# A change to a kernel

A Trainium2 kernel in raw Bass. Each change is traced through the code before it is run; then its result is given, and at the end why.

## The inputs

From the reference program:

~~~python
D_MODEL = 1024
BATCH = 1
SEQ = 1024
DEPTH = 1
DEC_BATCH = 1
DEC_SEQ = 32
PAST_LEN = 128
CHUNK = 64
Q_BLOCK = 128
T_BLOCK = 256
N_MEM = 256
EPS = 1e-6
NEG_INF = -1e30
MLA_HEADS = 8
MLA_Q_LORA = 384
MLA_KV_LORA = 256
MLA_NOPE = 64
MLA_ROPE = 32
MLA_V = 64
ROPE_THETA = 10000.0
MLA_SCALE = (MLA_NOPE + MLA_ROPE) ** -0.5
DIFF_HEADS = 8
DIFF_DH = 32
DIFF_V = 2 * DIFF_DH
DIFF_SCALE = DIFF_DH ** -0.5
MEM_HEADS = 4
MEM_DH = 128
MEM_SCALE = MEM_DH ** -0.5
PEER_HEADS = 8
PEER_NKEYS = 128
PEER_EXPERTS = PEER_NKEYS * PEER_NKEYS
PEER_DKEY = 256
PEER_HALF = PEER_DKEY // 2
PEER_TOPK = 16
BR_A = MLA_HEADS * MLA_V
BR_B = DIFF_HEADS * DIFF_V
BR_M = MEM_HEADS * MEM_DH
IN_SIZES = (MLA_Q_LORA, MLA_KV_LORA, MLA_ROPE, DIFF_HEADS * 2 * DIFF_DH, DIFF_HEADS * 2 * DIFF_DH, BR_B, BR_M)
IN_WIDTH = MLA_Q_LORA + MLA_KV_LORA + MLA_ROPE + 3 * DIFF_HEADS * 2 * DIFF_DH + BR_M
kernel_name = "streaming_hybrid_mla_diffattn_peer_step"
~~~

The reference program's inputs, by name, type and shape:

~~~text
x_prompt: float32 [1, 1024, 1024]
x_sample: float32 [1, 32, 1024]
cache_mla_ckv: float32 [1, 1, 128, 256]
cache_mla_krope: float32 [1, 1, 128, 32]
cache_diff_k: float32 [1, 1, 128, 8, 64]
cache_diff_v: float32 [1, 1, 128, 8, 64]
cache_mem_k: float32 [1, 1, 256, 4, 128]
cache_mem_v: float32 [1, 1, 256, 4, 128]
mem_prompt: float32 [1, 256, 1024]
norm_mix: float32 [1, 1024]
w_in: float32 [1, 1024, 2720]
mla_q_norm: float32 [1, 384]
w_uq: float32 [1, 384, 768]
mla_kv_norm: float32 [1, 256]
w_uk: float32 [1, 256, 512]
w_uv: float32 [1, 256, 512]
diff_lq1: float32 [1, 32]
diff_lk1: float32 [1, 32]
diff_lq2: float32 [1, 32]
diff_lk2: float32 [1, 32]
diff_subln: float32 [1, 64]
norm_mem: float32 [1, 1024]
w_mem_kv: float32 [1, 1024, 1024]
w_br_a: float32 [1, 512, 1024]
w_br_b: float32 [1, 512, 1024]
w_br_m: float32 [1, 512, 1024]
w_gate: float32 [1, 1024, 3072]
b_gate: float32 [1, 3072]
w_o: float32 [1, 1024, 1024]
norm_ffn: float32 [1, 1024]
peer_wq: float32 [1, 1024, 2048]
peer_subkeys: float32 [1, 8, 2, 128, 128]
peer_u: float32 [1, 16384, 1024]
peer_v: float32 [1, 16384, 1024]
norm_final: float32 [1024]
~~~

## The kernel

This version passes the check below. Parts that the changes do not touch are left out, as marked.

~~~python
from contextlib import ExitStack
import numpy as np
import concourse.bass as bass
from concourse import mybir
F32 = mybir.dt.float32
I32 = mybir.dt.int32
U32 = mybir.dt.uint32
ALU = mybir.AluOpType
ACT = mybir.ActivationFunctionType
AX = mybir.AxisListType.X
P = 128
D = 1024
DC = D // P
SEQ, DEC, PAST = 1024, 32, 128
# ... lines 15 to 22 left out
HEADS = 8
# ... lines 24 to 26 left out
BR = 512
# ... lines 28 to 33 left out
TOPK = 16
ATOMS = HEADS * TOPK
# ... lines 36 to 39 left out
def until(eng, sem, value, passed):
    eng.wait_ge(sem, value)
    if not isinstance(value, int):
        eng.sem_inc(passed, 1)
# ... lines 44 to 51 left out
    def sb(name, shape, dt=F32):
        return ctx.enter_context(nc.sbuf_tensor(f"{tag}_{name}", shape, dt))
# ... lines 54 to 59 left out
def beside(ex, kind, eng, tile, steps, i, of, half=None):
    if ex:
        groups = len(steps) // TOPK
        q = next(q for q in range(groups) if i < of * (q + 1) // groups)
        first, last = of * q // groups, of * (q + 1) // groups
        share = range(TOPK * (i - first) // (last - first), TOPK * (i - first + 1) // (last - first))
# ... lines 66 to 74 left out
def project_inputs(nc, a, s):
    MMS, TURNS = 10, 11
    with ExitStack() as ctx:
        sb, psum, sem = tools(nc, ctx, "A")
# ... lines 79 to 103 left out
        made, passed = sem("identity"), sem("loop_waits")
# ... lines 105 to 177 left out
        def _(pe):
            def turn(n, bank, blocks, top):
                if not (isinstance(n, int) and n < 2):
                    until(pe, t_copied, n - 1, passed)
                for b, src in enumerate(blocks):
                    last = pe.transpose(ps_t[bank][0:top, b * P:(b + 1) * P], src, ident[:, :])
                last.then_inc(turned, 1)
            def product(n, bank, lhs, w, lo, hi):
                if not (isinstance(n, int) and n < 4):
                    until(pe, m_copied, n - 3, passed)
                for c in range(len(lhs)):
                    last = pe.matmul(ps_m[bank][:, 0:hi - lo], lhs[c], w[:, c, lo:hi], start=(c == 0),
                                     stop=(c == len(lhs) - 1))
                last.then_inc(mm_done, 1)
# ... lines 192 to 240 left out
        def _(act):
            def copy(n, bank, dst, width, top, guard=None):
# ... lines 243 to 245 left out
                act.activation(dst, ps_t[bank][0:top, 0:width], ACT.Copy).then_inc(t_copied, 1)
# ... lines 247 to 278 left out
        def _(dve):
            def evacuate(n, bank, dst, width, scale=None):
                until(dve, mm_done, n + 1, passed)
                src = ps_m[bank][:, 0:width]
# ... lines 283 to 286 left out
            def square(col, src, width):
                dve.tensor_tensor_reduce(out=junk[:, 0:width], in0=src, in1=src, scale=1.0 / width, scalar=EPS,
# ... lines 289 to 371 left out
def cached_and_memory_keys(nc, a, s):
    with ExitStack() as ctx:
        sb, psum, sem = tools(nc, ctx, "B")
# ... lines 375 to 429 left out
        def _(pe):
            count = {"turn": 0, "mm": 0}
            def turn(blocks, top=P):
# ... lines 433 to 435 left out
                for b, src in enumerate(blocks):
                    last = pe.transpose(ps_t[n % 2][0:top, b * P:(b + 1) * P], src, ident[:, :])
                last.then_inc(turned, 1)
                count["turn"] += 1
            def product(lhs, w, lo):
# ... lines 441 to 443 left out
                for c in range(len(lhs)):
                    last = pe.matmul(ps_m[n % 4][:, :], lhs[c], w[:, c, lo:lo + BR], start=(c == 0),
                                     stop=(c == len(lhs) - 1))
                last.then_inc(mm_done, 1)
# ... lines 448 to 476 left out
        def _(act):
# ... lines 478 to 480 left out
            def copy(dst, width, top=P):
                n = count[0]
                act.wait_ge(turned, n + 1)
                src = ps_t[n % 2][0:top, 0:width]
                if len(dst.shape) == 3:
                    src = src.rearrange("p (c n) -> p c n", n=P)
                act.activation(dst, src, ACT.Copy).then_inc(t_copied, 1)
# ... lines 488 to 527 left out
class Span:
    def __init__(self, tiles, groups):
# ... lines 530 to 534 left out
        self.width = self.n // groups
# ... lines 536 to 550 left out
def attention(nc, a, s, span, tag, ex=None):
    BLOCKS = 4
    BANKS = 1 if ex else 2
# ... lines 554 to 560 left out
    WIDTH = {"mla": VD, "diff": VD, "mem": MDH}
    def done(g, per, n):
        return g * per + (per + n + 1)
    with ExitStack() as ctx:
        sb, psum, sem = tools(nc, ctx, tag)
# ... lines 566 to 596 left out
        made, passed = sem("identity"), sem("loop_waits")
# ... lines 598 to 618 left out
        def _(sp):
# ... lines 620 to 629 left out
            def load_values(buf, rows, cache, g, signal):
                cols = bass.ds(g * P, P)
                sp.dma_start(buf[:, 0:span.keys // P, :], tiles(rows[0:span.keys, :])[:, :, cols]).then_inc(signal, 16)
                if span.sample:
                    sp.dma_start(buf[:, KEY_TILES, :], cache[:, cols]).then_inc(signal, 16)
                    sp.dma_start(buf[0:DEC, KEY_TILES + 1, :], rows[SEQ:TOK, cols]).then_inc(signal, 16)
            q_cols = slice(span.lo, span.lo + NT * P)
            def loads(g, t, half):
                for u in range(2):
                    last = max(j[4] for j in jobs if j[0] == "mla" and j[1] == u)
                    until(sp, scored, done(g, SLOTS, last - SLOTS), passed)
# ... lines 641 to 664 left out
        def _(pe):
# ... lines 666 to 672 left out
            def scores(g, i):
# ... lines 674 to 680 left out
                for m in range(2 if kind == "diff" else 1):
                    free_slot(g, slot + m)
                    out = ps_s[(slot + m) % 2]
                    for c in range(0, keys, 512):
# ... lines 685 to 692 left out
                        last = pe.matmul(out[:, c:c + n], lhs, rhs, start=True, stop=True)
                    last.then_inc(scored, 1)
            def bank_free(g, n):
                until(pe, t_copied, done(g, TURNS, n - BANKS if n >= BANKS else -1), passed)
            def turn(g, i):
# ... lines 698 to 702 left out
                for n, c in enumerate(range(0, keys, BLOCKS * P)):
                    bank_free(g, group + n)
                    for b in range(c, min(keys, c + BLOCKS * P), P):
                        w = min(P, keys - b)
                        last = pe.transpose(ps_t[(group + n) % BANKS][0:w, b - c:b - c + P], probs[slot % 2][:, b:b + w], ident[:, :])
                    last.then_inc(turned, 1)
            def weigh(g, i):
# ... lines 710 to 715 left out
                for b in range(blocks):
# ... lines 717 to 722 left out
                    last = pe.matmul(ps_o[i % BANKS][:, 0:WIDTH[kind]], pT[i % 2][0:w, b * P:(b + 1) * P], v,
                                     start=(b == 0), stop=(b == blocks - 1))
                last.then_inc(pv_done, 1)
            def turn_o(g):
                for n, kind in enumerate(("mla", "diff", "mem")):
# ... lines 728 to 731 left out
                    for c in range(O_GROUPS):
                        group = GROUPS + O_GROUPS * n + c
                        bank_free(g, group)
                        for b in range(BLOCKS * c, min(BLOCKS * c + BLOCKS, NT)):
                            last = pe.transpose(ps_t[group % BANKS][:, (b - BLOCKS * c) * P:(b - BLOCKS * c + 1) * P], o[kind][:, b, :], ident[:, :])
                        last.then_inc(turned, 1)
# ... lines 738 to 757 left out
        def _(act):
# ... lines 759 to 766 left out
            def copy(g, i):
                _, _, _, keys, _, group = jobs[i]
                until(act, pv_done, done(g, JOBS, i - 2 if i >= 2 else -1), passed)
                for n, c in enumerate(range(0, keys, BLOCKS * P)):
# ... lines 771 to 773 left out
                    if full:
                        last = act.activation(pT[i % 2][:, c:c + full], bank[:, 0:full], ACT.Copy)
                    if (keys - c) % P and keys - c < BLOCKS * P:
                        w = (keys - c) % P
                        last = act.activation(pT[i % 2][0:w, c + full:c + full + P], bank[0:w, full:full + P], ACT.Copy)
                    last.then_inc(t_copied, 1)
# ... lines 780 to 789 left out
            def pair(g, tile, half):
# ... lines 791 to 801 left out
                for n, kind in enumerate(("mla", "diff", "mem")):
                    for c in range(O_GROUPS):
# ... lines 804 to 806 left out
                        act.activation(oT[kind][:, BLOCKS * c:BLOCKS * c + k, :].rearrange("p t n -> p (t n)"),
                                       ps_t[group % BANKS][:, 0:k * P], ACT.Copy).then_inc(t_copied, 1)
# ... lines 809 to 914 left out
def merge_branches(nc, a, s, mergedT, span, tag, ex=None, tile=None):
    GROUP = span.width
# ... lines 917 to 921 left out
    with ExitStack() as ctx:
        sb, psum, sem = tools(nc, ctx, tag)
# ... lines 924 to 931 left out
        passed = sem("loop_waits")
# ... lines 933 to 967 left out
        def _(pe):
# ... lines 969 to 971 left out
            def blocks(g):
                for n in range(UNITS):
# ... lines 974 to 981 left out
                    for c in range(4):
                        last = pe.matmul(ps_b[n % 2][:, 0:GROUP], w_br[par][:, b, c, :], oT[:, 4 * b + c, tok], start=(c == 0), stop=(c == 3))
                    last.then_inc(projected, 1)
# ... lines 985 to 1018 left out
def project_out(nc, a, s, mergedT, h2T, span, tag, ex=None, tile=None, heads=None):
    rows, NT = span.rows, len(span.tiles)
    with ExitStack() as ctx:
        sb, psum, sem = tools(nc, ctx, tag)
# ... lines 1023 to 1064 left out
        def _(pe):
            def project(t):
# ... lines 1067 to 1069 left out
                for i in range(2):
                    for c in range(DC):
                        last = pe.matmul(ps_o[t % 2][0:r, 512 * i:512 * i + 512], mergedT[:, c, t * P:t * P + r],
                                         w_o[:, c, 512 * i:512 * i + 512], start=(c == 0), stop=(c == DC - 1))
                last.then_inc(projected, 1)
# ... lines 1075 to 1077 left out
            for t in range(NT):
# ... lines 1079 to 1082 left out
                for i in range(2):
                    if t or i >= 2:
                        pe.wait_ge(t_copied, 2 * t + i - 1)
                    for b in range(4):
                        c = 4 * i + b
                        last = pe.transpose(ps_t[i][:, b * P:b * P + r], h2[t % 2][0:r, c * P:(c + 1) * P], ident[0:r, 0:r])
                    last.then_inc(turned, 1)
                beside(ex, "pe", pe, tile, steps, t, NT)
        @block.scalar
        def _(act):
# ... lines 1093 to 1095 left out
            for t in range(NT):
                take_root(t)
                r = rows[t]
                for i in range(2):
                    act.wait_ge(turned, 2 * t + i + 1)
                    act.activation(h2T[:, 4 * i:4 * i + 4, t * P:t * P + r],
                                   ps_t[i][:, :].rearrange("p (c n) -> p c n", n=P)[:, :, 0:r], ACT.Copy).then_inc(t_copied, 1)
# ... lines 1103 to 1124 left out
def score_experts(nc, a, s, h2T, span, tag, ex=None, tile=None, heads=None):
    rows, NT, GROUP = span.rows, len(span.tiles), span.width
# ... lines 1127 to 1132 left out
    with ExitStack() as ctx:
        sb, psum, sem = tools(nc, ctx, tag)
# ... lines 1135 to 1140 left out
        passed = sem("loop_waits")
# ... lines 1142 to 1159 left out
        @block.sync
        def _(sp):
            def load_weights(g, par):
                w = a["peer_wq"].rearrange("(c p) n -> p c n", p=P)
                sp.dma_start(w_q[par][:, :, :], w[:, :, bass.ds(g * (2 * QUERY) + par * QUERY, QUERY)]).then_inc(w_ready[par], 16)
                sp.dma_start(skT[par][:, :, :], s["skT"].rearrange("b d n -> d b n")[:, bass.ds(g * 4 + 2 * par, 2), :]).then_inc(w_ready[par], 16)
            def head_pair(g):
                for par in range(2):
                    until(sp, scored, done(g, SCORES, (par + 1) * NT - 1 - SCORES), passed)
                    load_weights(g, par)
            loop(sp, head_pair)
        @block.gpsimd
        def _(pool):
            if ex:
                ex.pool_tile(pool, tile, heads)
        @block.tensor
        def _(pe):
            pe.sem_inc(scored, SCORES)
            def head_pair(g):
                for par in range(2):
                    until(pe, w_ready[par], g * 32 + 32, passed)
                    for i in range(HALF):
                        n, j, t = par * HALF + i, i // span.groups, i % span.groups
                        until(pe, q_copied, done(g, SETS, n - 2), passed)
                        for c in range(DC):
                            last = pe.matmul(ps_q[n % 2][:, 0:GROUP], w_q[par][:, c, j * P:(j + 1) * P],
                                             h2T[:, c, t * GROUP:(t + 1) * GROUP], start=(c == 0), stop=(c == DC - 1))
                        last.then_inc(queried, 1)
                        experts_beside("pe", pe, g, n)
                    until(pe, q_copied, done(g, SETS, par * HALF + HALF - 1), passed)
                    for t in range(NT):
                        n = par * NT + t
                        until(pe, s_copied, done(g, SCORES, n - 2), passed)
                        for j in range(2):
                            last = pe.matmul(ps_s[n % 2][0:rows[t], j * P:(j + 1) * P], qT[par][:, j, t * P:t * P + rows[t]],
                                             skT[par][:, j, :], start=True, stop=True)
                        last.then_inc(scored, 1)
            loop(pe, head_pair)
        @block.scalar
        def _(act):
            act.sem_inc(q_copied, SETS)
            for i in range(2):
                act.sem_inc(sc_out[i], 16 * (1 + span.sample))
            def head_pair(g):
                for par in range(2):
                    until(act, scored, done(g, SCORES, (par + 1) * NT - 1 - SCORES), passed)
                    for i in range(HALF):
                        n, j, t = par * HALF + i, i // span.groups, i % span.groups
                        experts_beside("act_diag", act, g, n)
                        until(act, queried, g * SETS + (n + 1), passed)
                        act.activation(qT[par][:, j, t * GROUP:(t + 1) * GROUP], ps_q[n % 2][:, 0:GROUP], ACT.Copy).then_inc(q_copied, 1)
                        experts_beside("act_rest", act, g, n)
                    until(act, s_copied, done(g, SCORES, (par + 1) * NT - 1), passed)
                    dst = prompt_groups[:, bass.ds(g * 2 + par, 1), first_tile:first_tile + prompt_tiles, :].rearrange("p h t n -> p (h t) n")
                    act.dma_start(dst, sc[par][:, 0:prompt_tiles, :]).then_inc(sc_out[par], 16)
                    if span.sample:
                        row = (g * 2 + par) * DEC + KEY_TILES * HEADS * P
                        act.dma_start(sample_rows[bass.ds(row, DEC), :], sc[par][0:DEC, NT - 1, :]).then_inc(sc_out[par], 16)
            loop(act, head_pair)
            for i in range(2):
                act.wait_ge(sc_out[i], 16 * (1 + span.sample) * (n_iter + 1))
        @block.vector
        def _(dve):
            dve.sem_inc(s_copied, SCORES)
            def head_pair(g):
                for par in range(2):
                    for i in range(HALF):
                        experts_beside("dve", dve, g, par * HALF + i)
                    per = 16 * (1 + span.sample)
                    until(dve, sc_out[par], g * per + per, passed)
                    for t in range(NT):
                        n = par * NT + t
                        until(dve, scored, done(g, SCORES, n), passed)
                        dve.tensor_copy(sc[par][0:rows[t], t, :], ps_s[n % 2][0:rows[t], 0:QUERY]).then_inc(s_copied, 1)
            loop(dve, head_pair)
SLOTS_G = 8
PACK = P // DEC
PROMPT_GROUPS = KEY_TILES * HEADS
GROUPS_ALL = PROMPT_GROUPS + HEADS // PACK
RANK_AHEAD = 3
# ... lines 1240 to 1248 stand in the diff
        sb, psum, sem = tools(nc, ctx, "G")
        self.ident, self.fold = sb("ident", [P, P]), sb("fold", [P, DEC])
        self.h2, self.h2_next = sb("h2", [P, D]), sb("h2_next", [P, D])
        self.x1, self.y, self.acc, self.g_fin = sb("x1", [P, D]), sb("y", [P, D]), sb("acc", [P, D]), sb("g_fin", [P, D])
        self.u_rows = [sb(f"u_rows{i}", [P, D]) for i in range(SLOTS_G)]
        self.v_rows = [sb(f"v_rows{i}", [P, D]) for i in range(SLOTS_G)]
        self.sc = [sb(f"sc{i}", [P, 2, P]) for i in range(2)]
        self.rest = sb("rest", [P, 2, P])
        self.best1, self.pos1 = sb("best1", [P, 2, TOPK]), sb("pos1", [P, 2, TOPK], U32)
        self.pos1f = sb("pos1f", [P, 2, TOPK])
        self.cand = sb("cand", [P, TOPK, TOPK])
        self.cand_rest = sb("cand_rest", [P, TOPK, TOPK])
        self.best, self.sel = sb("best", [P, TOPK]), sb("sel", [P, TOPK], U32)
        self.part, self.partf = sb("part", [P, 2, TOPK], U32), sb("partf", [P, 2, TOPK])
        self.ranks = sb("ranks", [P, TOPK])
        self.hot = sb("hot", [P, 2 * TOPK, TOPK])
        self.key = sb("key", [P, 2, TOPK])
        self.nbest, self.esum, self.einv = sb("nbest", [P, 1]), sb("esum", [P, 1]), sb("einv", [P, 1])
        self.egate = sb("egate", [P, TOPK])
        self.idx = [sb(f"idx{h}", [P, TOPK], I32) for h in range(HEADS)]
        self.gates = [sb(f"gates{h}", [P, TOPK]) for h in range(HEADS)]
# ... lines 1270 to 1276 stand in the diff
        self.made, self.ranks_made, self.fold_made = sem("identity"), sem("ranks_made"), sem("fold_made")
        self.g_in, self.h2_in, self.h2_copied, self.x1_in = sem("g_in"), sem("h2_in"), sem("h2_copied"), sem("x1_in")
        self.sc_in = [sem(f"sc_in{i}") for i in range(2)]
        self.u_in = [sem(f"u_in{i}") for i in range(SLOTS_G)]
        self.v_in = [sem(f"v_in{i}") for i in range(SLOTS_G)]
        self.scores_read, self.ranked = sem("scores_read"), sem("ranked")
        self.gate_max, self.gate_exped = sem("gate_max"), sem("gate_exped")
        self.dotted, self.group_dotted = sem("dotted"), sem("group_dotted")
        self.gelu_done, self.weighted = sem("gelu_done"), sem("weighted")
        self.diag_made, self.weighed, self.added = sem("diag_made"), sem("weighed"), sem("added")
        self.y_taken, self.squares, self.roots = sem("y_taken"), sem("squares"), sem("roots")
        self.y_ready, self.y_out = sem("y_ready"), sem("y_out")
    @staticmethod
    def last_of_run(t):
        return isinstance(t, int) and t + 1 in RUNS.values()
    def follows(self, t, h):
        heads = HEADS // PACK if isinstance(t, int) and t == SAMPLE else HEADS
        return not (self.last_of_run(t) and h == heads - 1)
    def ranks_group(self, t, h):
        if not isinstance(t, int) or t == SAMPLE:
            return not isinstance(t, int)
        end = GROUPS_ALL if t >= len(FIRST.tiles) else len(FIRST.tiles) * HEADS
        return t * HEADS + h + RANK_AHEAD < end
    @staticmethod
    def weighed_at(n, c):
        return n * len(ON_PE) + (len(ON_PE) + ON_PE.index(c) + 1)
    @staticmethod
    def added_at(n, c):
        return n * len(ON_DVE) + (len(ON_DVE) + ON_DVE.index(c) + 1)
    def pool_start(self, pool):
        make_identity(pool, self.ident, self.made)
        pool.iota(self.ranks[:, :], pattern=[[1, TOPK]], base=0, channel_multiplier=0,
                  allow_small_or_imprecise_dtypes=True).then_inc(self.ranks_made, 1)
        pool.dma_start(self.g_fin[:, :], self.a["norm_final"].to_broadcast([P, D])).then_inc(self.g_in, 16)
        self.pool_run(pool, 0)
    def gather(self, pool, buf, table, slot, c, signal):
        pool.indirect_dma_start(out=buf[:, :], out_offset=None, in_=table,
                                in_offset=bass.IndirectOffsetOnAxis(ap=self.idx[slot][:, c:c + 1], axis=0)).then_inc(signal, 16)
    def load_scores(self, pool, m, par):
        if not (isinstance(m, int) and m < 2):
            until(pool, self.scores_read, m - 1, self.passed)
        src = self.s["sc"][m, :, :] if isinstance(m, int) else self.s["sc"][bass.ds(m, 1), :, :].rearrange("g p n -> (g p) n")
        pool.dma_start(self.sc[par][:, :, :].rearrange("p j n -> p (j n)"), src).then_inc(self.sc_in[par], 16)
    def load_h2(self, pool, t):
        rows = self.s["h2"]
        if isinstance(t, int) and t == SAMPLE:
            for q in range(PACK):
                pool.dma_start(self.h2_next[DEC * q:DEC * (q + 1), :], rows[SEQ:TOK, :]).then_inc(self.h2_in, 16)
        else:
            own = slice(t * P, (t + 1) * P) if isinstance(t, int) else bass.ds(t * P, P)
            pool.dma_start(self.h2_next[:, :], rows[own, :]).then_inc(self.h2_in, 16)
    def pool_run(self, pool, t):
        n = t * HEADS
        for i in range(2):
            self.load_scores(pool, n + i, i % 2)
        if t:
            pool.wait_ge(self.h2_copied, t)
        self.load_h2(pool, t)
        pool.wait_ge(self.ranked, n + 1)
        for c in range(TOPK):
            if n or c >= SLOTS_G:
                pool.wait_ge(self.dotted, n * TOPK + c - SLOTS_G + 1)
            self.gather(pool, self.u_rows[c % SLOTS_G], self.a["peer_u"], 0, c, self.u_in[c % SLOTS_G])
        self.load_scores(pool, n + 2, 0)
    def pool_tile(self, pool, t, heads):
        sample = isinstance(t, int) and t == SAMPLE
        for h in heads:
            n = t * HEADS + h
            follow = self.follows(t, h)
            if self.ranks_group(t, h):
                self.load_scores(pool, n + RANK_AHEAD, (h + 1) % 2)
            if follow:
                until(pool, self.ranked, n + 2, self.passed)
            for c in range(TOPK):
                k = c % SLOTS_G
                count, signal = (self.added_at, self.added) if c in ON_DVE else (self.weighed_at, self.weighed)
                last_use = count(n, c - SLOTS_G) if c >= SLOTS_G else count(n - 1, c + SLOTS_G)
                until(pool, signal, last_use, self.passed)
                self.gather(pool, self.v_rows[k], self.a["peer_v"], h % HEADS, c, self.v_in[k])
                if follow:
# ... lines 1357 to 1460 left out
            self.dot(dve, n, 0, c)
        self.weigh(dve, n, 0, 0)
        for piece in range(4):
            self.rank(dve, n + 2, 0, 2, piece)
        self.gate(dve, n + 2, 2)
    def weigh(self, dve, m, par, slot):
        until(dve, self.gelu_done, m + 1, self.passed)
        until(dve, self.diag_made, (m + 1) * len(ON_PE), self.passed)
        dve.drain()
        dve.tensor_tensor(self.weights[par][:, :], self.gelus[par][:, :], self.gates[slot][:, :], ALU.mult).then_inc(self.weighted, 1)
    def dve_step(self, dve, t, h, c):
        n, par = t * HEADS + h, h % 2
        if self.ranks_group(t, h) and c % 3 == 2 and c < 12:
            if c == 2:
                until(dve, self.weighed, (n + 1) * len(ON_PE), self.passed)
            self.rank(dve, n + RANK_AHEAD, (h + 1) % 2, (h + RANK_AHEAD) % HEADS, c // 3)
        if self.follows(t, h):
            if h == HEADS - 1 and c == 0:
                self.copy_h2(dve, t + 1)
            self.dot(dve, n + 1, (h + 1) % 2, c)
        if c in ON_DVE:
            k = c % SLOTS_G
            until(dve, self.v_in[k], n * 32 + (c // SLOTS_G * 16 + 16), self.passed)
            dve.drain()
            weight = self.weights[par][:, c:c + 1]
            if h == 0 and c == ON_DVE[0]:
                dve.tensor_scalar(self.acc[:, :], self.v_rows[k][:, :], weight, None, ALU.mult).then_inc(self.added, 1)
            else:
                dve.scalar_tensor_tensor(out=self.acc[:, :], in0=self.v_rows[k][:, :], scalar=weight, in1=self.acc[:, :],
                                         op0=ALU.mult, op1=ALU.add).then_inc(self.added, 1)
        if c == TOPK - 1 and self.follows(t, h):
            self.weigh(dve, n + 1, (h + 1) % 2, (h + 1) % HEADS)
        if c == TOPK - 1 and self.ranks_group(t, h):
            self.gate(dve, n + RANK_AHEAD, (h + RANK_AHEAD) % HEADS)
    def dve_finish(self, dve, t):
        sample = isinstance(t, int) and t == SAMPLE
        r = DEC if sample else P
        x1, y = self.x1, self.y
        if sample:
            dve.wait_ge(self.weighed, (GROUPS_ALL + 1) * len(ON_PE) + 1)
        else:
            until(dve, self.weighed, self.weighed_at(t * HEADS + (HEADS - 1), ON_PE[-1]), self.passed)
        until(dve, self.x1_in, t * 16 + 16, self.passed)
        dve.tensor_tensor(x1[0:r, :], self.ps_y[0:r, :], x1[0:r, :], ALU.add).then_inc(self.y_taken, 1)
        dve.drain()
        if not sample:
            dve.tensor_tensor(x1[:, :], x1[:, :], self.acc[:, :], ALU.add)
            dve.drain()
        until(dve, self.y_out, t * 16 + 16, self.passed)
        dve.tensor_tensor_reduce(out=y[0:r, :], in0=x1[0:r, :], in1=x1[0:r, :], scale=1.0 / D, scalar=EPS,
                                 op0=ALU.mult, op1=ALU.add, accum_out=self.ms[0:r, :])
        dve.drain().then_inc(self.squares, 1)
        until(dve, self.roots, t + 1, self.passed)
        dve.reciprocal(self.rs[0:r, :], self.root[0:r, :])
        dve.drain()
        dve.scalar_tensor_tensor(out=y[0:r, :], in0=x1[0:r, :], scalar=self.rs[0:r, 0:1], in1=self.g_fin[0:r, :],
                                 op0=ALU.mult, op1=ALU.mult).then_inc(self.y_ready, 1)
    def gate_exp(self, act, m):
        until(act, self.gate_max, m + 1, self.passed)
        act.activation(self.egate[:, :], self.best[:, :], ACT.Exp, bias=self.nbest[:, 0:1], accum_out=self.esum[:, 0:1]).then_inc(self.gate_exped, 1)
    def gelu(self, act, m, par):
        until(act, self.group_dotted, m + 1, self.passed)
        act.activation(self.gelus[par][:, :], self.dots[par][:, :], ACT.Gelu).then_inc(self.gelu_done, 1)
    def act_start(self, act):
        act.wait_ge(self.made, 2)
        act.sem_inc(self.diag_made, 2 * len(ON_PE))
        self.act_run(act, 0)
    def act_run(self, act, t):
        n = t * HEADS
        self.gate_exp(act, n)
        self.gate_exp(act, n + 1)
        self.gelu(act, n, 0)
        self.gate_exp(act, n + 2)
    def act_diag(self, act, t, h, c):
        n = t * HEADS + h
        if c in ON_PE:
            i = ON_PE.index(c)
            sample = isinstance(t, int) and t == SAMPLE
            matrix, width = (self.fold, DEC) if sample else (self.ident, P)
            if i == 0:
# ... lines 1541 to 1548 stand in the diff
        if c == 10 and self.ranks_group(t, h):
            self.gate_exp(act, n + RANK_AHEAD)
        if c == TOPK - 1 and self.follows(t, h):
            self.gelu(act, n + 1, (h + 1) % 2)
    def act_finish(self, act, t):
        r = DEC if isinstance(t, int) and t == SAMPLE else P
        until(act, self.squares, t + 1, self.passed)
        act.activation(self.root[0:r, :], self.ms[0:r, :], ACT.Sqrt).then_inc(self.roots, 1)
    def pe_start(self, pe):
        pe.sem_inc(self.weighed, len(ON_PE))
    def pe_step(self, pe, t, h, c):
        if c not in ON_PE:
            return
        n, k, i = t * HEADS + h, c % SLOTS_G, ON_PE.index(c)
        sample = isinstance(t, int) and t == SAMPLE
        r = DEC if sample else P
        if h == 0 and i == 0:
            until(pe, self.y_taken, t + 1, self.passed)
        until(pe, self.v_in[k], n * 32 + (c // SLOTS_G * 16 + 16), self.passed)
# ... lines 1568 to 1574 stand in the diff
        if isinstance(t, int) and t == SAMPLE:
            pe.wait_ge(self.added, self.added_at(GROUPS_ALL - 1, ON_DVE[-1]))
            for half in range(2):
                cols = slice(512 * half, 512 * (half + 1))
                last = pe.matmul(self.ps_y[0:DEC, cols], self.fold[:, :], self.acc[:, cols], start=False, stop=True)
            last.then_inc(self.weighed, 1)
    def atom(self, kind, eng, t, k):
        parts = {"pe": (self.pe_step, self.pe_finish), "dve": (self.dve_step, self.dve_finish),
                 "act": (self.act_diag, self.act_rest, self.act_finish),
                 "act_diag": (self.act_diag,), "act_rest": (self.act_rest, self.act_finish)}[kind]
        last = k == (TOPK * HEADS // PACK if isinstance(t, int) and t == SAMPLE else ATOMS) - 1
        for part in parts:
            if part not in (self.pe_finish, self.dve_finish, self.act_finish):
                part(eng, t, k // TOPK, k % TOPK)
            elif last:
                part(eng, t)
    def second_run(self):
        first, loops = len(FIRST.tiles), KEY_TILES - 1 - len(FIRST.tiles)
        with self.nc.Block() as block:
            def tiles(kind, eng):
                with eng.Fori(0, loops) as i:
                    for k in range(ATOMS):
                        self.atom(kind, eng, i + first, k)
                for k in range(ATOMS):
                    self.atom(kind, eng, KEY_TILES - 1, k)
                for k in range(TOPK * HEADS // PACK):
                    self.atom(kind, eng, SAMPLE, k)
            @block.gpsimd
            def _(pool):
                self.pool_run(pool, first)
                with pool.Fori(0, loops) as i:
                    self.pool_tile(pool, i + first, range(HEADS))
                self.pool_tile(pool, KEY_TILES - 1, range(HEADS))
                self.pool_tile(pool, SAMPLE, range(HEADS // PACK))
                pool.wait_ge(self.y_ready, SAMPLE + 2)
                pool.dma_start(self.s["y"][P + SEQ:P + TOK, :], self.y[0:DEC, :]).then_inc(self.y_out, 16)
                pool.wait_ge(self.y_out, 16 * (SAMPLE + 2))
            @block.vector
            def _(dve):
                self.dve_run(dve, first)
                tiles("dve", dve)
            @block.scalar
            def _(act):
                self.act_run(act, first)
                tiles("act", act)
            @block.tensor
            def _(pe):
                tiles("pe", pe)
def build(nc, a, outs):
    s = dict(outs)
    for name, shape in (("hT", (DC, P, ROWS)), ("vm", (KEYS, BR)), ("kT", (HEADS, QK, KEYS)), ("qT", (HEADS, QK, ROWS)),
                        ("dkT", (4, P, KEYS)), ("dqT", (4, P, ROWS)), ("mqT", (MEM_HEADS, P, ROWS)),
                        ("mkT", (2, MEM_HEADS, P, MEM)), ("oT", (3 * BR // P, P, ROWS)), ("skT", (2 * HEADS, P, P)),
                        ("x1", (ROWS, D)), ("h2", (ROWS, D)), ("h2T", (DC, P, ROWS)), ("sc", (66, P, 2 * P))):
        s[name] = nc.dram_tensor(f"scratch_{name}", shape, F32, kind="Internal").ap()
    project_inputs(nc, a, s)
    cached_and_memory_keys(nc, a, s)
    attention(nc, a, s, FIRST, "C1")
    with ExitStack() as ctx:
        mergedT = ctx.enter_context(nc.sbuf_tensor("mergedT1", [P, DC, FIRST.n], F32))
        merge_branches(nc, a, s, mergedT, FIRST, "D1")
        h2T = ctx.enter_context(nc.sbuf_tensor("h2T1", [P, DC, FIRST.n], F32))
        project_out(nc, a, s, mergedT, h2T, FIRST, "E1")
        score_experts(nc, a, s, h2T, FIRST, "F1")
    with ExitStack() as experts_ctx:
        ex = Experts(nc, experts_ctx, a, s)
        attention(nc, a, s, SECOND, "C2", ex)
        with ExitStack() as ctx:
            mergedT = ctx.enter_context(nc.sbuf_tensor("mergedT2", [P, DC, SECOND.n], F32))
            merge_branches(nc, a, s, mergedT, SECOND, "D2", ex, 2)
            h2T = ctx.enter_context(nc.sbuf_tensor("h2T2", [P, DC, SECOND.n], F32))
            project_out(nc, a, s, mergedT, h2T, SECOND, "E2", ex, 3, range(0, 3))
            score_experts(nc, a, s, h2T, SECOND, "F2", ex, 3, range(3, HEADS))
        ex.second_run()
_WEIGHTS = ["norm_mix", "w_in", "mla_q_norm", "w_uq", "mla_kv_norm", "w_uk", "w_uv", "diff_lq1", "diff_lk1",
            "diff_lq2", "diff_lk2", "diff_subln", "norm_mem", "w_mem_kv", "w_br_a", "w_br_b", "w_br_m", "w_gate",
            "b_gate", "w_o", "norm_ffn", "peer_wq", "peer_subkeys", "peer_u", "peer_v", "norm_final",
            "cache_mla_ckv", "cache_mla_krope", "cache_diff_k", "cache_diff_v", "cache_mem_k", "cache_mem_v",
            "mem_prompt"]
def rotary_table():
# ... lines 1655 to 1699 left out
~~~

## The check

Each version is built for the chip and then run in the instruction-level simulator with its race detector on. The run must end, and the outputs must be finite and agree with the reference within bounds. A version can fail by a data race, a semaphore race, a deadlock, NaN or inf, wrong values, a read of memory that it has not written, or a refusal by the build. The simulator fills memory that was never written with NaN and refuses most reads of bytes that still belong to an earlier tile.

## Change 1, to the kernel above

~~~diff
--- before.py
+++ after.py
@@ -1240,9 +1240,10 @@
 SAMPLE = KEY_TILES
 RUNS = {0: len(FIRST.tiles), len(FIRST.tiles): TILES}
 LOWEST = -3.0e38
-DVE_SLOTS = (3, 7)
+DVE_SLOTS = (1, 4, 6)
 ON_DVE = [c for c in range(TOPK) if c % SLOTS_G in DVE_SLOTS]
 ON_PE = [c for c in range(TOPK) if c % SLOTS_G not in DVE_SLOTS]
+DIAGS = next(n for n in (4, 5, 6) if len(ON_PE) % n == 0)
 class Experts:
     def __init__(self, nc, ctx, a, s):
         self.nc, self.a, self.s = nc, a, s
@@ -1270,7 +1271,7 @@
         self.dots = [sb(f"dots{i}", [P, TOPK]) for i in range(2)]
         self.gelus = [sb(f"gelus{i}", [P, TOPK]) for i in range(2)]
         self.weights = [sb(f"weights{i}", [P, TOPK]) for i in range(2)]
-        self.diag = [sb(f"diag{i}", [P, P]) for i in range(4)]
+        self.diag = [sb(f"diag{i}", [P, P]) for i in range(DIAGS)]
         self.ms, self.root, self.rs = sb("ms", [P, 1]), sb("root", [P, 1]), sb("rs", [P, 1])
         self.ps_y = psum("y_sum", [P, D])
         self.passed = sem("loop_waits")
@@ -1541,8 +1542,8 @@
                 until(act, self.weighted, n + 1, self.passed)
                 if sample:
                     act.wait_ge(self.fold_made, 1)
-            until(act, self.weighed, n * len(ON_PE) + (len(ON_PE) + i - 3), self.passed)
-            act.activation(self.diag[i % 4][:, 0:width], matrix[:, 0:width], ACT.Copy,
+            until(act, self.weighed, n * len(ON_PE) + (len(ON_PE) + i + 1 - DIAGS), self.passed)
+            act.activation(self.diag[i % DIAGS][:, 0:width], matrix[:, 0:width], ACT.Copy,
                            scale=self.weights[h % 2][:, c:c + 1]).then_inc(self.diag_made, 1)
     def act_rest(self, act, t, h, c):
         n = t * HEADS + h
@@ -1568,7 +1569,7 @@
         until(pe, self.diag_made, n * len(ON_PE) + (2 * len(ON_PE) + i + 1), self.passed)
         for half in range(2):
             cols = slice(512 * half, 512 * (half + 1))
-            last = pe.matmul(self.ps_y[0:r, cols], self.diag[i % 4][:, 0:r], self.v_rows[k][:, cols],
+            last = pe.matmul(self.ps_y[0:r, cols], self.diag[i % DIAGS][:, 0:r], self.v_rows[k][:, cols],
                              start=(h == 0 and i == 0), stop=(not sample and h == HEADS - 1 and c == ON_PE[-1]))
         last.then_inc(self.weighed, 1)
     def pe_finish(self, pe, t):
~~~

### Trace

1. Hunks in order.
 - Constants: `DVE_SLOTS` becomes (1, 4, 6) and `DIAGS` is new. `ON_DVE` and `ON_PE` change, and with them every count on `weighed`, `added` and `diag_made`.
 - `self.diag` gets `DIAGS` tiles.
 - `act_diag`: the wait constant on `weighed` and the index into `diag`.
 - `pe_step`: the index into `diag` for the stationary operand.

2. Values. `ON_DVE` = [1,4,6,9,12,14], 6 entries. `ON_PE` = [0,2,3,5,7,8,10,11,13,15], 10 entries. 10 % 4 = 2 and 10 % 5 = 0, so `DIAGS` = 5. It is defined at module level after `ON_PE` and before the class, so every use resolves. SBUF grows by one [P, P] tile, 512 bytes per partition; the total cannot be formed from the printed lines.

3. Does the diagonal ring hold across groups? Atom j = 10n + i uses `diag[i % 5]`, which equals j % 5 since 10 is a multiple of 5. The previous user is j - 5. `weighed` starts at 10 through `pe_start`, so its completion gives 10 + j - 4. The wait is `n * 10 + (10 + i + 1 - 5)` = 10 + j - 4. First trip: 6, already met. n=0, i=5: 11, the increment after i=0. n=1, i=0: 16, the sixth atom (i=5), which used `diag[0]`. Last, n=65, i=9: 665, and j-5 = 654 completes at 10+655 = 665. Exact throughout.

4. Does PE read a finished diagonal? `diag_made` starts at 20 and the wait is 10n + 20 + i + 1, the increment of that same activation. Index `i % DIAGS` matches on both sides. For the sample, width and stationary slice are both 32 columns.

5. Are `v_rows` refilled too early? Each slot has one consumer, since both lists are chosen by `c % SLOTS_G`. Slot 1: the gather at c=9 waits `added_at(n,1)` = 6n+7; the gather at c=1 waits `added_at(n-1,9)` = 6n+4, the fourth entry of group n-1. Slot 7: c=15 waits `weighed_at(n,7)` = 10n+15; c=7 waits `weighed_at(n-1,15)` = 10n+10. `v_in[k]` receives 32 per group, and each consumer's threshold is met before the next gather is allowed, so DMA completions do not mix. The initial increment of `added` lies in left-out lines; the printed `added_at` needs it to be `len(ON_DVE)`.

6. The accumulator. `acc` is first written at h=0, c=`ON_DVE[0]`=1, by `tensor_scalar`, before c=4 reads it. The previous tile's read in `dve_finish` is followed by `dve.drain()`. Each later `acc` update has a drain in front. The sample's PE read waits `added_at(65,14)` = 390+12 = 402, equal to 6 + 66*6.

7. PSUM group. `start` fires at h=0, i=0 (c=0) on both banks. `stop` moves to c=15 through `ON_PE[-1]`. `dve_finish` waits `weighed_at(8t+7, 15)` = 10(8t+7)+20, the whole tile. The sample waits 671: 10 + 660 + the fold product. The next tile's first product waits `y_taken`, so the read and write of these banks stay apart.

8. Atom 15 now belongs to PE, while `weigh` runs at c=15. Could `weigh(n+1)` overwrite weights still in use? Its wait is 10(n+2) on `diag_made`, hence all diagonals through group n-1, the last ACT readers of that parity. DVE's own readers of n-1 are earlier, with a drain between. Group n's diagonal 15 reads the other parity.

9. Is there a new cycle? ACT's diagonal 15 waits for PE's c=7 (value 10n+15), exactly eight atoms back; the old ring of four reached fewer atoms back, so this is looser. `gelu(n+1)` follows it on ACT, and `weigh(n+1)` waits for that; PE's c=7 needs no `weigh(n+1)`. ACT at c=10 waits for `gate_max`, whose increment is unseen; DVE's rank pieces run through c=11. DVE reaching that needs gathers up to c=10, which need PE's c=2 and DVE's c=1: available.

10. Pool now waits at c=9 for DVE's step 1, and where a next group follows, the u gather at c=9 already needed the dot of that step, so there PE's later atoms gain no further dependence. `rank` at c=2 waits 10(n+1), PE's c=15 of group n-1, in an earlier step of `beside`. `dve_finish` waits for atom 15 of the same share; in `score_experts`, PE reaches it with `q_copied` from ACT only. DVE's placement in the attention and merge phases is left out.

11. Weighing: no fault found. The riskiest access is ACT's rewrite of `diag[i % DIAGS]` across a group boundary, closed by the wait `len(ON_PE) + i + 1 - DIAGS` together with 10 % 5 = 0. The remaining risk is an unseen schedule or a hard-coded count. The forecast is a pass.

Verdict before the run: it passes the check (chance of passing: 88 in 100).

### Result

The version passed the check.

## Why change 1 passed

A near version failed with a data race:

~~~text
RaceCondition: Single-core race (core 0)
WRITE(G_diag0) without proper synchronization with prior op READ(G_diag0) which is PE instruction #3799, but this WRITE is only synchronized with PE instructions through #3797.
Prior Instruction I-14196 :  PE Matmult out=[dt.float32@G_y_sum_set+512:[[1024, 128], [1, 512]]] in=[dt.float32@G_v_rows5_set+512:[[1024, 128], [1, 512]], dt.float32@G_diag0_set:[[128, 128], [1, 128]]] start_tensor_calc=False stop_tensor_calc=False tile_size=(128, 128) tile_position=(0, 0)  update:S[G_weighed]++1
[cut]
~~~

From that version to this one:

~~~diff
--- before.py
+++ after.py
@@ -1244,4 +1244,5 @@
 ON_DVE = [c for c in range(TOPK) if c % SLOTS_G in DVE_SLOTS]
 ON_PE = [c for c in range(TOPK) if c % SLOTS_G not in DVE_SLOTS]
+DIAGS = next(n for n in (4, 5, 6) if len(ON_PE) % n == 0)
 class Experts:
     def __init__(self, nc, ctx, a, s):
@@ -1271,5 +1272,5 @@
         self.gelus = [sb(f"gelus{i}", [P, TOPK]) for i in range(2)]
         self.weights = [sb(f"weights{i}", [P, TOPK]) for i in range(2)]
-        self.diag = [sb(f"diag{i}", [P, P]) for i in range(4)]
+        self.diag = [sb(f"diag{i}", [P, P]) for i in range(DIAGS)]
         self.ms, self.root, self.rs = sb("ms", [P, 1]), sb("root", [P, 1]), sb("rs", [P, 1])
         self.ps_y = psum("y_sum", [P, D])
@@ -1542,6 +1543,6 @@
                 if sample:
                     act.wait_ge(self.fold_made, 1)
-            until(act, self.weighed, n * len(ON_PE) + (len(ON_PE) + i - 3), self.passed)
-            act.activation(self.diag[i % 4][:, 0:width], matrix[:, 0:width], ACT.Copy,
+            until(act, self.weighed, n * len(ON_PE) + (len(ON_PE) + i + 1 - DIAGS), self.passed)
+            act.activation(self.diag[i % DIAGS][:, 0:width], matrix[:, 0:width], ACT.Copy,
                            scale=self.weights[h % 2][:, c:c + 1]).then_inc(self.diag_made, 1)
     def act_rest(self, act, t, h, c):
@@ -1569,5 +1570,5 @@
         for half in range(2):
             cols = slice(512 * half, 512 * (half + 1))
-            last = pe.matmul(self.ps_y[0:r, cols], self.diag[i % 4][:, 0:r], self.v_rows[k][:, cols],
+            last = pe.matmul(self.ps_y[0:r, cols], self.diag[i % DIAGS][:, 0:r], self.v_rows[k][:, cols],
                              start=(h == 0 and i == 0), stop=(not sample and h == HEADS - 1 and c == ON_PE[-1]))
         last.then_inc(self.weighed, 1)
~~~

The riskiest point is ACT's rewrite of a `diag` tile across a group boundary. With `DVE_SLOTS = (1, 4, 6)`, `ON_PE` has 10 entries. Both sides index by `i`, which restarts each group, while the wait counts back along the continuous `weighed` sequence. The code's rule: the ring length must divide `len(ON_PE)`, and the wait must name the atom one ring length back.

`DIAGS` is 5, and 10 % 5 = 0. For group n, i = 0, the last user of `diag[0]` is i = 5 of group n-1, whose products bring `weighed` to 10n + 6. The wait, 10n + 10 + 0 + 1 - 5, is exactly that.

The near version kept four tiles. There `diag[0]` serves i = 0, 4 and 8, so the next group's i = 0 must wait for 10n + 9, but `i - 3` gives only 10n + 7. Its message fits: the read of `G_diag0` multiplies `G_v_rows5`. Only c = 13 is both slot 5 and `diag[0]`, and it is `ON_PE[8]`. The conflicting write is cut from the message, but only the next group's i = 0 fits: the later writes of `diag[0]` in that group, i = 4 and i = 8, wait for 10n + 11 and 10n + 15, both past 10n + 9. The printed lines do not show how PE instructions are numbered, so why the covered range ends exactly at #3797 is not settled here.

The earlier kernel's 12 entries made 12 % 4 = 0, which protected the same lines. The message shows the race; a chip run is not run.

The trace in hindsight. The forecast was right. Step 3 decided it, with values 6, 11, 16 and 665 that recount correctly. Step 9's "exactly eight atoms back" holds only when counted in c, as `ATOMS` counts. In step 3's numbering c = 15 is i = 9 and c = 7 is i = 4, five back, which is the ring length. Step 10's "with `q_copied` from ACT only" is false: PE in `score_experts` also waits on `w_ready` and on `s_copied`, which DVE increments. Those DVE copies for par 0 precede its par 1 work, so no cycle follows. Steps 5, 9 and 10 rested partly on left-out lines: the start of `added`, the increment of `gate_max`, and the u gathers and DVE's placement. The pass settles these doubts for the simulated run only.

To carry over. When a change alters how many items per group pass through a ring indexed by a per-group counter, check that the reuse wait covers the tile's actual last reader across the group boundary; a wait that counts one ring length back does so only if the ring length divides the new count.
